# A change to a kernel

A Trainium2 kernel in raw Bass. Each change is traced through the code before it is run; then its result is given, and at the end why.

## The inputs

From the reference program:

~~~python
D_MODEL = 1024
BATCH = 1
SEQ = 512
DEPTH = 1
DEC_BATCH = 1
DEC_SEQ = 1024
PAST_LEN = 128
GRID_W = 64
N_Q_HEADS = 8
N_KV_HEADS = 2
GQA_GROUP = N_Q_HEADS // N_KV_HEADS
HEAD_DIM = 64
ATTN_WIDTH = N_Q_HEADS * HEAD_DIM
KV_WIDTH = N_KV_HEADS * HEAD_DIM
ROPE_THETA = 10000.0
Q_BLOCK = 128
M_HEADS = 4
M_HEAD_DIM = 128
M_WIDTH = M_HEADS * M_HEAD_DIM
M_CHUNK = 64
N_GATE_PRE = 4 * M_HEADS
D_FF = 2816
CONV_W = 3
EPS = 1e-6
IN_SIZES = (ATTN_WIDTH, KV_WIDTH, KV_WIDTH,
            M_WIDTH, M_WIDTH, M_WIDTH, M_WIDTH,
            N_GATE_PRE,
            D_MODEL, D_MODEL)
D_IN = ATTN_WIDTH + 2 * KV_WIDTH + 4 * M_WIDTH + N_GATE_PRE + 2 * D_MODEL
kernel_name = "hybrid_axial_gqa_mlstm_convffn_encoder"
_drawn_inputs = setup_inputs
def setup_inputs(seed: int = 0) -> dict:
    key = jax.random.key(seed)
    ks = jax.random.split(key, 24)
    f32 = jnp.float32
    def w(k, shape, fan_in):
        return jax.random.normal(k, shape, f32) * (fan_in ** -0.5)
    def gain(k, shape):
        return 1.0 + 0.05 * jax.random.normal(k, shape, f32)
    kb = jax.random.split(ks[17], 4)
    fbias = jnp.linspace(3.0, 6.0, M_HEADS, dtype=f32)
    b_if = jnp.concatenate([
        0.1 * jax.random.normal(kb[0], (M_HEADS,), f32),
        fbias + 0.1 * jax.random.normal(kb[1], (M_HEADS,), f32),
        0.1 * jax.random.normal(kb[2], (M_HEADS,), f32),
        fbias + 0.1 * jax.random.normal(kb[3], (M_HEADS,), f32)])
    b_if = jnp.tile(b_if[None], (DEPTH, 1))
    return {
        "x_prompt": jax.random.normal(ks[0], (BATCH, SEQ, D_MODEL), f32),
        "x_sample": jax.random.normal(ks[1], (DEC_BATCH, DEC_SEQ, D_MODEL), f32),
        "norm_mix_pre": gain(ks[2], (DEPTH, D_MODEL)),
        "w_in": w(ks[3], (DEPTH, D_MODEL, D_IN), D_MODEL),
        "b_if": b_if,
        "q_norm": gain(ks[4], (DEPTH, HEAD_DIM)),
        "k_norm": gain(ks[5], (DEPTH, HEAD_DIM)),
        "mlstm_norm": gain(ks[6], (DEPTH, M_WIDTH)),
        "w_attn_o": w(ks[7], (DEPTH, ATTN_WIDTH, D_MODEL), ATTN_WIDTH),
        "w_mlstm_o": w(ks[8], (DEPTH, M_WIDTH, D_MODEL), M_WIDTH),
        "w_out": w(ks[9], (DEPTH, D_MODEL, D_MODEL), D_MODEL),
        "norm_mix_post": gain(ks[10], (DEPTH, D_MODEL)),
        "norm_ffn_pre": gain(ks[11], (DEPTH, D_MODEL)),
        "w_up": w(ks[12], (DEPTH, D_MODEL, 2 * D_FF), D_MODEL),
        "conv_w": w(ks[13], (DEPTH, CONV_W, D_FF), CONV_W),
        "conv_b": 0.01 * jax.random.normal(ks[14], (DEPTH, D_FF), f32),
        "w_down": w(ks[15], (DEPTH, D_FF, D_MODEL), D_FF),
        "norm_ffn_post": gain(ks[16], (DEPTH, D_MODEL)),
    }
def setup_inputs(seed=0):
    import zlib
    import numpy as np
    out = dict(_drawn_inputs(seed))
    spreads = {}
    factors = {'q_norm': 8.0, 'k_norm': 8.0, 'conv_b': 8.0, 'mlstm_norm': 2.683}
    for name, (base, spread) in spreads.items():
        noise = np.random.default_rng([zlib.crc32(name.encode()), seed]).standard_normal(out[name].shape)
        drawn = base * np.exp(spread * noise) if base else spread * noise
        out[name] = __import__('jax').numpy.asarray(drawn.astype(out[name].dtype))
    for name, factor in factors.items():
        out[name] = (out[name] * factor).astype(out[name].dtype)
    return out
~~~

## The kernel

This version passes the check below. Parts that the changes do not touch are left out, as marked.

~~~python
from contextlib import ExitStack
import concourse.bass as bass
from concourse import mybir
F32 = mybir.dt.float32
F32R = mybir.dt.float32r
ACT = mybir.ActivationFunctionType
ALU = mybir.AluOpType
AX_X = mybir.AxisListType.X
P = 128
D = 1024
KD = D // P
SEG_TILES = (4, 8)
NT = sum(SEG_TILES)
TOK = NT * P
CH = 512
NCH = TOK // CH
# ... lines 17 to 22 left out
MH, MD = 4, 128
# ... lines 24 to 32 left out
COL_GA = COL_GATE + N_GATE
# ... lines 34 to 39 stand in the diff
    eng.wait_ge(semaphore, value)
    eng.sem_inc(k.waits_apart, 1)
def mm3(pe, out, w_hi, w_lo, x_hi, x_lo, first, last, **kw):
    pe.matmul(out, w_hi, x_hi, start=first, stop=False, **kw)
    pe.matmul(out, w_lo, x_hi, start=False, stop=False, **kw)
    return pe.matmul(out, w_hi, x_lo, start=False, stop=last, **kw)
def norm_and_qkv(nc, k):
    with ExitStack() as ctx:
        def sb(name, shape, dt=F32):
            return ctx.enter_context(nc.sbuf_tensor(name, shape, dt))
        used = []
# ... lines 51 to 56 stand in the diff
        raw = sb("wqkv_raw", [P, 4, WQ])
# ... lines 58 to 64 left out
        h_hi = [sb(f"h_hi{b}", [P, KD, P], F32R) for b in range(2)]
        h_lo = [sb(f"h_lo{b}", [P, KD, P], F32R) for b in range(2)]
# ... lines 67 to 72 left out
        qk_r = sb("qk_r", [P, NHEADS_QK, HEAD])
# ... lines 74 to 80 stand in the diff
        w_in = [sem(f"qkv_w_in{b}") for b in range(4)]
# ... lines 82 to 85 left out
        h_hi_done, h_lo_done = sem("h_hi_done"), sem("h_lo_done")
        h_out, v_out, qkT_out = ([sem(f"{n}{b}") for b in range(2)] for n in ("h_out", "v_out", "qkT_out"))
# ... lines 88 to 94 left out
        block = ctx.enter_context(nc.Block())
        wv = k.w_in.rearrange("(t p) n -> t p n", p=P)
        tile_of_h = [x.rearrange("(a p) t -> p a t", p=P) for x in (k.h_hi, k.h_lo)]
# ... lines 98 to 103 stand in the diff
                if t >= 2:
# ... lines 105 to 107 left out
            def load_w(kt):
                if kt >= 4:
                    sp.wait_ge(w_split, kt - 3)
                sp.dma_start(raw[:, kt % 4, 0:QKV], wv[kt, :, 0:QKV]).then_inc(w_in[kt % 4], 16)
# ... lines 112 to 119 stand in the diff
                sp.dma_start(k.v_lo[cols(t), :], v_lo[:, t % 2, :].bitcast(F32)).then_inc(v_out[t % 2], 16)
# ... lines 121 to 125 left out
            load_w(0)
            load_x(1)
            for kt in range(1, 4):
                load_w(kt)
# ... lines 130 to 134 left out
            for kt in range(4, KD):
                load_w(kt)
            for t in range(3, NT + 4):
# ... lines 138 to 141 left out
                if 0 <= t - 4 < NT:
# ... lines 143 to 149 stand in the diff
        @block.scalar
        def _(act):
# ... lines 152 to 161 left out
            def keep_hi(t):
                act.wait_ge(x_turned, t + 1)
# ... lines 164 to 170 stand in the diff
                if t:
                    act.wait_ge(qk_summed, t)
                act.activation(qk_sq[:, :, :].rearrange("p h d -> p (h d)"), pQ[:, b, 0:QK],
# ... lines 174 to 176 left out
                act.activation(v_hi[:, b, :], pQ[:, b, QK:QKV], ACT.Copy).then_inc(v_copied, 1)
# ... lines 178 to 181 left out
                act.activation(g_pad[:, b, :].rearrange("p (a d n) -> p d a n", a=2, d=2)[:, :, :, 0:MH],
                               pQ[:, b, QKV:WQ].rearrange("p (d a n) -> p d a n", d=2, a=2),
                               ACT.Copy).then_inc(gates_placed, 1)
# ... lines 185 to 187 left out
            def keep_qkT(t):
# ... lines 189 to 191 left out
                act.activation(qkT_hi[:, t % 2, :, :], pR[:, 0:QK // P, :], ACT.Copy).then_inc(qkT_copied, 1)
                act.activation(k.gates[:, cols(t)], pR[:, QK // P, :], ACT.Copy).then_inc(gates_kept, 1)
            def w_high(kt):
                act.wait_ge(w_in[kt % 4], 32 * (kt // 4 + 1))
                act.activation(wq_hi[:, kt, :], raw[:, kt % 4, :], ACT.Copy).then_inc(w_hi_done, 1)
# ... lines 197 to 208 left out
            for t in range(NT):
# ... lines 210 to 212 left out
                if t + 3 < NT:
# ... lines 214 to 220 stand in the diff
                dve.wait_ge(w_hi_done, kt + 1)
                dve.tensor_tensor(wq_lo[:, kt, :], raw[:, kt % 4, :], wq_hi[:, kt, :].bitcast(F32),
                                  ALU.subtract).then_inc(w_split, 1)
            def scale(t):
# ... lines 225 to 230 left out
                dve.scalar_tensor_tensor(out=xs[:, b, :], in0=x_t[:, b, :], scalar=stat[:, 4 + b:5 + b],
# ... lines 232 to 238 stand in the diff
                dve.wait_ge(qk_squared, t + 1)
# ... lines 240 to 242 left out
                dve.tensor_tensor(v_lo[:, b, :], pQ[:, b, QK:QKV], v_hi[:, b, :].bitcast(F32),
# ... lines 244 to 277 left out
            for t in range(NT):
# ... lines 279 to 281 left out
                if t + 3 < NT:
# ... lines 283 to 289 stand in the diff
            for t in range(NT):
# ... lines 291 to 312 left out
        def _(pe):
            def turn_x(t):
# ... lines 315 to 317 left out
                for kt in range(KD):
                    last = pe.transpose(pT[:, kt, :], xs[:, t % 2, kt * P:(kt + 1) * P], k.ident[:, :])
                last.then_inc(x_turned, 1)
            def project(t):
                b = t % 2
                pe.wait_ge(h_lo_done, t + 1)
                if t >= 2:
                    pe.wait_ge(qk_normed, t - 1)
                    pe.wait_ge(v_split, t - 1)
                    pe.wait_ge(gates_placed, t - 1)
                for c0, c1 in ((0, CH), (CH, WQ)):
# ... lines 329 to 335 stand in the diff
                pe.wait_ge(qk_rot, 2 * t + 2)
# ... lines 337 to 346 left out
            project(0)
# ... lines 348 to 420 stand in the diff
    def keep(self, act, g):
        act.wait_ge(self.product, g + 1)
        if g >= self.OUT:
            act.wait_ge(self.z_out[g % self.OUT], 16 * (g // self.OUT))
# ... lines 425 to 445 stand in the diff
            return ctx.enter_context(nc.sbuf_tensor(name, shape, dt))
        used = []
        def sem(name):
# ... lines 449 to 455 stand in the diff
        NU, NS = len(UNITS), len(STEPS)
        FIRST = [STEPS.index((u, 0)) for u in range(NU)] + [NS]
        LEAD = 4
        PIECES = [[] for _ in range(NS + LEAD)]
        BEGUN = [0]
        for u in range(NU):
            at = range(FIRST[u - 1] - 3, FIRST[u] - 3) if u else range(-LEAD, -LEAD + 1)
            n = 4 * KT[u] // 4
# ... lines 464 to 471 stand in the diff
        ones = sb("att_ones", [P, 2], F32R)
# ... lines 473 to 505 left out
        def slots():
# ... lines 507 to 511 left out
        def ended_before(i):
            return ENDS[i + LEAD - 1] if i > -LEAD else []
# ... lines 514 to 532 left out
        def _(sp):
# ... lines 534 to 546 left out
            def load_v(g, s):
                t = slice(0, SEG_TILES[0]) if s == 0 else slice(SEG_TILES[0], NT)
                for half, src in ((0, k.v_hi), (1, k.v_lo)):
                    sp.dma_start(v_both[:, t, half * H2:(half + 1) * H2].bitcast(F32),
                                 src.rearrange("(t p) d -> p t d", p=P)[:, t, g * H2:(g + 1) * H2]).then_inc(v_in[s], 16)
            def store_a(u):
                g, c, h = UNITS[u]
                sp.wait_ge(normed, u + 1)
# ... lines 555 to 578 stand in the diff
                    if u >= 1 and u + 2 < NU:
                        load_q(u + 2)
                if i == seg1:
# ... lines 582 to 584 left out
                    load_v(1, 0)
# ... lines 586 to 588 left out
                if i == half_way:
                    sp.wait_ge(weighed, half_way)
                    load_v(1, 1)
# ... lines 592 to 611 stand in the diff
        @block.gpsimd
        def _(pool):
# ... lines 614 to 627 left out
        def _(act):
# ... lines 629 to 635 left out
            def keep_hi(i):
# ... lines 637 to 639 left out
                act.activation(p_hi[:, i % 3, :], probs[:, i % 2, :], ACT.Copy).then_inc(hi_done, 1)
            def keep_top(u):
                act.wait_ge(m_turned, u + 1)
                act.wait_ge(q_in[u % 3], 48 * (u // 3 + 1))
                act.activation(q_m[H2:H2 + 1, u % 3, :], pM[H2:H2 + 1, turn_bank(u), :], ACT.Copy).then_inc(m_kept, 1)
            def halve(u):
# ... lines 646 to 648 left out
                act.activation(o_half[:, :], pO[H2:P, :], ACT.Copy).then_inc(halved, 1)
            def gate_parts(n):
# ... lines 651 to 653 left out
                elif n == 1:
                    act.activation(gf[:, :], k.gates[R:2 * R, :], ACT.Identity, bias=bias_f[:, 0:1]).then_inc(g_act, 1)
                elif n == 2:
                    act.wait_ge(g_act, 2)
                    act.activation(t0[:, :], gf[:, :], ACT.Abs).then_inc(g_act, 1)
                elif n == 3:
                    act.wait_ge(g_act, 3)
                    act.activation(t1[:, :], t0[:, :], ACT.Exp, scale=-1.0).then_inc(g_act, 1)
# ... lines 662 to 669 stand in the diff
                if i + 1 >= 0 and i + 1 < NS:
                    keep_hi(i + 1)
                for u in starting(i + 3):
# ... lines 673 to 685 stand in the diff
                    act.activation(k.floor[:, d, n0:n1, :],
# ... lines 687 to 690 left out
        def _(dve):
# ... lines 692 to 751 left out
            def gate_scans(n):
# ... lines 753 to 762 left out
                elif n < 10:
                    dve.wait_ge(g_dve, 6)
                    scan(t0, gi, ALU.max, n - 6)
                elif n == 10:
                    dve.wait_ge(g_dve, 10)
                    dve.tensor_scalar(gf[:, :], t0[:, :], -1.0, None, ALU.mult).then_inc(g_dve, 1)
                elif n == 11:
# ... lines 770 to 772 left out
                dve.memset(dst[:, :], 0.0).then_inc(bias_zero, 1)
# ... lines 774 to 781 stand in the diff
                for u in ending(i - 2):
                    invert(u)
                for u in ending(i - 3):
                    normalise(u)
# ... lines 786 to 793 stand in the diff
                    top(u)
                for u in ending(i):
# ... lines 796 to 803 stand in the diff
                    last = dve.tensor_copy(k.a_col[:, d, n0:n1, :],
                                           gate_banks[0][bank][:, 0:(n1 - n0) * R].rearrange("p (t r) -> p t r", r=R)[:, :, 32 * d:32 * d + MH])
            last.then_inc(g_cols, 1)
# ... lines 807 to 817 stand in the diff
# ... lines 818 to 879 left out
            for i in slots():
                due = DUE[i + LEAD]
# ... lines 882 to 886 left out
                project(due // 3)
                if i + 2 >= 0 and i + 2 < NS:
# ... lines 889 to 893 left out
                half_done = len(PIECES[i + LEAD]) // 2
                for u, p in PIECES[i + LEAD][:half_done]:
                    piece(u, p)
# ... lines 897 to 904 stand in the diff
            turn_gates(t0, gate_banks[1])
    return used
def mlstm(nc, k):
    with ExitStack() as ctx:
        def sb(name, shape, dt=F32):
            return ctx.enter_context(nc.sbuf_tensor(name, shape, dt))
        used = []
# ... lines 912 to 918 stand in the diff
# ... lines 919 to 946 left out
        STEPS = [(c, i) for c in range(NCH) for i in range(*SEG_OF_CHUNK[c])]
        ONE = []
# ... lines 949 to 954 left out
        NS, NI = len(STEPS), len(ONE)
        LAST = [max(m for m, x in enumerate(ONE) if STEPS[x[0]][0] == c) for c in range(NCH)]
        ITEMS = [(n, m) for n in range(MH) for m in range(NI)]
        FIRST = [n * NI + min(m for m, x in enumerate(ONE) if x[0] == s) for n in range(MH) for s in range(NS)]
        DIAG = [x for x, (n, m) in enumerate(ITEMS) if ONE[m][4] is not None]
# ... lines 960 to 962 left out
# ... lines 963 to 970 stand in the diff
            n, m = ITEMS[x]
# ... lines 972 to 978 left out
        def made_ready(x):
            n, m = divmod(x, NI)
# ... lines 981 to 986 left out
        def _(sp):
# ... lines 988 to 994 left out
            def load_neg(j):
                n, c = divmod(j, NCH)
                if n:
                    sp.wait_ge(decayed, last_of(j - NCH) + 1)
                    sp.wait_ge(masked, sum(1 for x in DIAG if x <= last_of(j - NCH)))
                for d in range(2):
                    sp.dma_start(negA[:, d, cut(c)], k.negA[d * MH + n, cut(c)].partition_broadcast(P))\
# ... lines 1002 to 1020 stand in the diff
                        load_qkv(j + 2)
                for j in after(x, 1):
# ... lines 1023 to 1037 stand in the diff
            def mask(y):
                x = DIAG[y]
                n, m = ITEMS[x]
                s, d, _, _, b = ONE[m]
# ... lines 1042 to 1048 left out
            def add_up(x):
                n, m = ITEMS[x]
                s, d, b0, b1, _ = ONE[m]
# ... lines 1052 to 1063 left out
            asked = 0
# ... lines 1065 to 1071 left out
        def _(act):
            def prepare(j):
# ... lines 1074 to 1078 left out
                act.activation(k_hi[:, cut(c)], raw[:, b, 1, :], ACT.Copy, scale=MD ** -0.5).then_inc(hi_qk, 1)
                act.activation(q_hi[:, cut(c)], raw[:, b, 0, :], ACT.Copy).then_inc(hi_qk, 1)
                act.wait_ge(v_turned, j + 1)
                act.activation(v_hi[:, 4 * c:4 * c + 4, :], pV[:, 0, :, :], ACT.Copy).then_inc(v_hi_done, 1)
# ... lines 1083 to 1103 left out
            def keep_hi(x):
                s, d, b0, b1, _ = ONE[ITEMS[x][1]]
# ... lines 1106 to 1108 left out
                act.activation(w_hi[:, x % RING, b0 * P:b1 * P], w_all[:, x % RING, b0 * P:b1 * P],
                               ACT.Copy).then_inc(hi_done, 1)
            def keep_num(j):
                act.wait_ge(weighed, last_of(j) + 1)
                if j:
# ... lines 1114 to 1121 stand in the diff
                    decays(x + 1)
# ... lines 1123 to 1125 left out
                for j in after(x, SUMS):
# ... lines 1127 to 1134 stand in the diff
        @block.vector
        def _(dve):
            def prepare(j):
                n, c = divmod(j, NCH)
# ... lines 1139 to 1141 left out
                tiles = slice(4 * c, 4 * c + 4)
                dve.tensor_scalar(a_head[:, :, tiles], k.a_col[:, :, tiles, n], 1.0, None, ALU.mult).then_inc(a_ready, 1)
# ... lines 1144 to 1152 left out
            def multiply(x):
                n, m = ITEMS[x]
                s, d, b0, b1, _ = ONE[m]
                cols = slice(b0 * P, b1 * P)
                dve.wait_ge(decayed, x + 1)
                dve.wait_ge(scored, NS * n + s + 1)
                dve.tensor_tensor(w_all[:, x % RING, cols], w_all[:, x % RING, cols],
                                  pS[:, (NS * n + s) % 2, cols], ALU.mult).then_inc(multiplied, 1)
            def keep_lo(x):
                s, d, b0, b1, _ = ONE[ITEMS[x][1]]
# ... lines 1163 to 1192 left out
            def divide(j):
                n, c = divmod(j, NCH)
# ... lines 1195 to 1202 left out
                dve.wait_ge(scaled, 2 * j + 2)
# ... lines 1204 to 1211 stand in the diff
                    multiply(x + 1)
                if x < len(ITEMS):
# ... lines 1214 to 1216 left out
                if x < len(ITEMS):
                    for j in made_ready(x):
# ... lines 1219 to 1226 stand in the diff
                    denominators(j)
# ... lines 1228 to 1238 stand in the diff
                pe.wait_ge(raw_in[b], 48 * (j // 2 + 1))
                if j:
                    pe.wait_ge(v_split, j)
                divided = sum(1 for y in range(NCH * MH) if last_of(y) + TURN <= ready_at[j])
# ... lines 1243 to 1247 left out
            def scores(t):
                n, s = divmod(t, NS)
# ... lines 1250 to 1255 left out
            def weigh(x):
                n, m = ITEMS[x]
                s, d, b0, b1, _ = ONE[m]
# ... lines 1259 to 1292 left out
            for x in range(len(ITEMS)):
# ... lines 1294 to 1301 stand in the diff
                for j in after(x, TURN):
                    turn_back(j, sum(1 for r in ready_at.values() if r < x))
# ... lines 1304 to 1310 stand in the diff
                    if FIRST[t] == x and t + 2 < NS * MH:
                        scores(t + 2)
                    weigh(x)
                    project(due // 2)
# ... lines 1315 to 1317 left out
def mlstm_norm(nc, k):
    with ExitStack() as ctx:
        def sb(name, shape, dt=F32):
            return ctx.enter_context(nc.sbuf_tensor(name, shape, dt))
        def sem(name):
            return ctx.enter_context(nc.semaphore(name))
# ... lines 1324 to 1330 left out
        pT = ctx.enter_context(nc.psum_tensor("pNT", [P, 2, NT, P], F32))
# ... lines 1332 to 1338 left out
        def _(sp):
# ... lines 1340 to 1344 left out
            for h in range(MH):
                if h >= 2:
                    sp.wait_ge(gated, h - 1)
                sp.dma_start(sig_o[:, h % 2, :], k.zT[(3 * MH + h) * P:(3 * MH + h + 1) * P, :]).then_inc(o_in[h % 2], 16)
        @block.scalar
        def _(act):
            def m_hi(h):
                act.wait_ge(gated, h + 1)
                act.activation(k.b_hi[:, MH + h, :], mT_st[:, h % 2, :], ACT.Copy).then_inc(m_hi_done, 1)
# ... lines 1354 to 1357 left out
            for h in range(MH):
# ... lines 1359 to 1366 left out
                act.activation(k.b_hi[:, h, :], k.a_T[:, h, :], ACT.Copy).then_inc(a_hi_done, 1)
# ... lines 1368 to 1371 left out
        def _(pool):
# ... lines 1373 to 1379 left out
        def _(dve):
# ... lines 1381 to 1422 left out
        def _(pe):
# ... lines 1424 to 1430 left out
def late_half(nc, k):
    with ExitStack() as ctx:
        def sem(name):
            return ctx.enter_context(nc.semaphore(name))
        X_hi, X_lo = k.b_hi, k.b_lo
        KB = MW // P
        def allocate(stack):
            def sb(name, shape, dt=F32):
                return stack.enter_context(nc.sbuf_tensor(name, shape, dt))
            return sb
        with ExitStack() as first:
# ... lines 1442 to 1454 left out
            row = sb("o_row", [P, D])
# ... lines 1456 to 1459 left out
        sb = allocate(ctx)
# ... lines 1461 to 1471 left out
        with ExitStack() as banks:
# ... lines 1473 to 1475 left out
            pT = banks.enter_context(nc.psum_tensor("pHT", [P, KD, P], F32))
# ... lines 1477 to 1482 left out
        product, mixed, added = sem("b_product"), sem("mixed"), sem("m_added2")
# ... lines 1484 to 1488 left out
        turned, h_hi_done, h_lo_done = sem("h2_turned"), sem("h2_hi_done"), sem("h2_lo_done")
# ... lines 1490 to 1511 left out
        def cols(t):
            return slice(t * P, (t + 1) * P)
# ... lines 1514 to 1522 left out
        def _(sp):
# ... lines 1524 to 1565 left out
            sp.wait_ge(product, MERGED)
# ... lines 1567 to 1628 left out
        def _(act):
# ... lines 1630 to 1650 left out
            def keep_hi(t):
                act.wait_ge(turned, t + 1)
                act.activation(X_hi[:, :, cols(t)], pT[:, :, :], ACT.Copy).then_inc(h_hi_done, 1)
# ... lines 1654 to 1668 left out
            def copy_gate(f):
                for c in range(NCH):
                    act.wait_ge(s.gated, NCH * f + c + 2)
                    act.wait_ge(s.conv_s, 3 * NCH * f + 1)
                    act.activation(gate[:, PAD_AT[c]:PAD_AT[c] + CH], pG[:, c, :], ACT.Copy).then_inc(s.gate_copied, 1)
            def gelus(f):
                for c in range(NCH):
# ... lines 1676 to 1682 left out
                    act.activation(act_hi[:, c * CH:(c + 1) * CH], gelu[:, :], ACT.Copy).then_inc(s.act_h, 1)
# ... lines 1684 to 1696 left out
        def _(dve):
            def split_wb(f):
                dve.wait_ge(wb_in, 32 * (f + 1))
                if f >= 2:
                    dve.wait_ge(product, NCH * (f - 1))
# ... lines 1702 to 1705 left out
            def mix(f, c):
# ... lines 1707 to 1712 left out
                dve.wait_ge(product, at + 1)
# ... lines 1714 to 1724 left out
            def split_m(t):
                dve.wait_ge(m_in[t % 2], 16 * (t // 2 + 1))
                rows = o_raw[:, t % 2, :].rearrange("p (a t) -> p a t", t=P)
                dve.wait_ge(product, MERGED - NCH + t // 4 + 1)
# ... lines 1729 to 1748 left out
            def keep_lo(t):
                dve.wait_ge(h_hi_done, t + 1)
# ... lines 1751 to 1776 left out
            def place(i, odd, j):
                c = 3 * odd + j
                return 6 * i + c, c % 2, 3 * i + c // 2
# ... lines 1780 to 1868 left out
        def _(pe):
            for f in range(KD):
                pe.wait_ge(wb_split, f + 1)
                for c in range(NCH):
# ... lines 1873 to 1880 left out
                    last.then_inc(product, 1)
# ... lines 1882 to 1912 left out
            def ups(f, at_split, w_hi, w_lo, bank, done, free, chunks=range(NCH), shared=False):
                pe.wait_ge(s.wsplit, at_split + 2)
                for c in chunks:
# ... lines 1916 to 1921 left out
                    last.then_inc(done, 1)
# ... lines 1923 to 1966 left out
class Loops:
    def __init__(self, ctx, nc):
        def sem(name):
            return ctx.enter_context(nc.semaphore(name))
        self.raw_in = [sem(f"ffn_in{b}") for b in range(2)]
        self.whi, self.wsplit = sem("ffn_whi"), sem("ffn_wsplit")
        self.gated, self.gate_copied, self.vald, self.downed = (sem("gate_done"), sem("gate_copied"),
                                                                sem("val_done"), sem("down_done"))
        self.conv_s, self.gelu_done, self.act_f32 = sem("conv_steps"), sem("gelu_done"), sem("act_f32")
        self.act_h, self.act_l, self.summed = sem("act_h"), sem("act_l"), sem("y_summed")
# ... lines 1977 to 1982 left out
def clear(nc, semaphores):
    with nc.Block() as block:
        @block.gpsimd
        def _(pool):
            for s in semaphores:
                pool.sem_clear(s)
def constants(nc, k):
    made = k.made
    with nc.Block() as block:
        @block.gpsimd
        def _(pool):
# ... lines 1994 to 2005 left out
def encoder_block(nc, x, norm_mix_pre, w_in, b_if, q_norm, k_norm, mlstm_norm_w, w_attn_o, w_mlstm_o, w_out,
# ... lines 2007 to 2012 left out
    def scratch(name, shape, dt=F32):
# ... lines 2014 to 2016 left out
    k.h_hi, k.h_lo = (scratch(f"hT_{s}_scratch", (D, TOK)) for s in ("hi", "lo"))
    k.aT = scratch("aT_scratch", (MW, TOK))
    k.zT = scratch("zT_scratch", (4 * MW + 2 * D, TOK))
    k.negA = scratch("negA_scratch", (2 * MH, TOK))
    k.mergedT, k.x1 = scratch("mergedT_scratch", (D, TOK)), scratch("x1_scratch", (TOK, D))
    with ExitStack() as ctx:
        def sb(stack, name, shape, dt=F32):
            return stack.enter_context(nc.sbuf_tensor(name, shape, dt))
        k.ident, k.mask = sb(ctx, "ident", [P, P]), sb(ctx, "mask", [P, 2, P])
        k.eps, k.one = sb(ctx, "eps", [P, 1]), sb(ctx, "one", [P, 1])
        k.made = ctx.enter_context(nc.semaphore("constants_made"))
        k.waits_apart = ctx.enter_context(nc.semaphore("waits_apart"))
        constants(nc, k)
# ... lines 2030 to 2035 stand in the diff
# ... lines 2036 to 2072 left out
~~~

## The check

Each version is built for the chip and then run in the instruction-level simulator with its race detector on. The run must end, and the outputs must be finite and agree with the reference within bounds. A version can fail by a data race, a semaphore race, a deadlock, NaN or inf, wrong values, a read of memory that it has not written, or a refusal by the build. The simulator fills memory that was never written with NaN and refuses most reads of bytes that still belong to an earlier tile.

## Change 1, to the kernel above

~~~diff
--- before.py
+++ after.py
@@ -34,6 +34,7 @@
 Q_SCALE = HEAD ** -0.5
 NEG = -1.0e30
 SEG_OF_CHUNK = [(0, 4), (4, 12), (4, 12)]
+A_GROUPS = 4
 def ring(i, c):
     return 2 * i + c, c % 2, i + c // 2
 def wait_apart(eng, k, semaphore, value):
@@ -51,6 +52,7 @@
         def sem(name):
             used.append(ctx.enter_context(nc.semaphore(name)))
             return used[-1]
+        fill = k.fill
         WQ = QKV + N_GATE
         wq_hi = sb("wqkv_hi", [P, KD, WQ], F32R)
         wq_lo = sb("wqkv_lo", [P, KD, WQ], F32R)
@@ -74,7 +76,9 @@
         qkT_hi, qkT_lo = (sb(f"qkT_{s}", [P, 2, QK // P, P], F32R) for s in ("hi", "lo"))
         stat = sb("stat", [P, 8])
         qstat = sb("qstat", [P, 4, NHEADS_QK])
-        pT = ctx.enter_context(nc.psum_tensor("pT", [P, KD, P], F32))
+        pT2 = ctx.enter_context(nc.psum_tensor("pT", [P, 2, CH], F32))
+        pT = pT2[:, :, :].rearrange("p b (a t) -> p (b a) t", t=P)
+        fill.pZ = pT2
         pQ = ctx.enter_context(nc.psum_tensor("pQ", [P, 2, D], F32))
         pR = ctx.enter_context(nc.psum_tensor("pR", [P, KD, P], F32))
         gain_in, const_in = sem("mix_gain_in"), sem("const_in")
@@ -98,6 +102,10 @@
         tile_of_qk = [x.rearrange("(a p) t -> p a t", p=P) for x in (k.qk_hi, k.qk_lo)]
         def cols(t):
             return slice(t * P, (t + 1) * P)
+        def h_tile(t):
+            if t < CH // P:
+                return fill.h_hi[:, 0:KD, cols(t)], fill.h_lo[:, 0:KD, cols(t)]
+            return h_hi[t % 2][:, :, :], h_lo[t % 2][:, :, :]
         @block.sync
         def _(sp):
             def load_x(t):
@@ -112,8 +120,8 @@
                 sp.dma_start(raw[:, kt % 4, QKV:WQ], wv[kt, :, COL_GATE:COL_GATE + N_GATE]).then_inc(w_in[kt % 4], 16)
             def store_h(t):
                 sp.wait_ge(h_lo_done, t + 1)
-                sp.dma_start(tile_of_h[0][:, :, cols(t)], h_hi[t % 2][:, :, :].bitcast(F32)).then_inc(h_out[t % 2], 16)
-                sp.dma_start(tile_of_h[1][:, :, cols(t)], h_lo[t % 2][:, :, :].bitcast(F32)).then_inc(h_out[t % 2], 16)
+                sp.dma_start(tile_of_h[0][:, :, cols(t)], h_tile(t)[0].bitcast(F32)).then_inc(h_out[t % 2], 16)
+                sp.dma_start(tile_of_h[1][:, :, cols(t)], h_tile(t)[1].bitcast(F32)).then_inc(h_out[t % 2], 16)
             def store_v(t):
                 sp.wait_ge(v_split, t + 1)
                 sp.dma_start(k.v_hi[cols(t), :], v_hi[:, t % 2, :].bitcast(F32)).then_inc(v_out[t % 2], 16)
@@ -143,7 +151,14 @@
                     store_v(t - 4)
                 if 0 <= t - 5 < NT:
                     store_qk(t - 5)
+                if t in (5, 7, 9, 11):
+                    fill.load_w(sp, (t - 5) // 2)
+            fill.load_w(sp, 4)
+            fill.store(sp, 0)
             store_qk(NT - 1)
+            for g in range(1, A_GROUPS):
+                fill.load_w(sp, g + 4)
+                fill.store(sp, g)
             for done in (h_out, v_out, qkT_out):
                 for b in range(2):
                     sp.wait_ge(done[b], 32 * (NT // 2))
@@ -164,7 +179,7 @@
                 if t >= 2:
                     act.wait_ge(qkv_done, t - 1)
                     act.wait_ge(h_out[t % 2], 32 * (t // 2))
-                act.activation(h_hi[t % 2][:, :, :], pT[:, :, :], ACT.Copy).then_inc(h_hi_done, 1)
+                act.activation(h_tile(t)[0], pT, ACT.Copy).then_inc(h_hi_done, 1)
             def qk_stats(t):
                 b = t % 2
                 act.wait_ge(qkv_done, t + 1)
@@ -214,7 +229,14 @@
                     statistics(t + 3)
                 if t:
                     keep_qkT(t - 1)
+                if t in (6, 8):
+                    fill.high(act, (t - 6) // 2)
+            fill.keep(act, 0)
+            fill.high(act, 2)
             keep_qkT(NT - 1)
+            for g in range(1, A_GROUPS):
+                fill.keep(act, g)
+                fill.high(act, g + 2)
         @block.vector
         def _(dve):
             def split_w(kt):
@@ -232,7 +254,7 @@
                                          in1=gain[:, :], op0=ALU.mult, op1=ALU.mult).then_inc(x_scaled, 1)
             def keep_lo(t):
                 dve.wait_ge(h_hi_done, t + 1)
-                dve.tensor_tensor(h_lo[t % 2][:, :, :], pT[:, :, :], h_hi[t % 2][:, :, :].bitcast(F32),
+                dve.tensor_tensor(h_tile(t)[1], pT, h_tile(t)[0].bitcast(F32),
                                   ALU.subtract).then_inc(h_lo_done, 1)
             def qk_norm(t):
                 b = t % 2
@@ -283,7 +305,12 @@
                     scale(t + 3)
                 if t:
                     keep_qk_lo(t - 1)
+                if t in (6, 8):
+                    fill.low(dve, (t - 6) // 2)
+            fill.low(dve, 2)
             keep_qk_lo(NT - 1)
+            for g in range(1, A_GROUPS):
+                fill.low(dve, g + 2)
         @block.gpsimd
         def _(pool):
             pool.wait_ge(const_in, 64)
@@ -329,7 +356,7 @@
                     for kt in range(KD):
                         if not t:
                             pe.wait_ge(w_split, kt + 1)
-                        last = mm3(pe, pQ[:, b, c0:c1], h_hi[b][:, kt, :], h_lo[b][:, kt, :],
+                        last = mm3(pe, pQ[:, b, c0:c1], h_tile(t)[0][:, kt, :], h_tile(t)[1][:, kt, :],
                                    wq_hi[:, kt, c0:c1], wq_lo[:, kt, c0:c1], kt == 0, kt == KD - 1)
                 last.then_inc(qkv_done, 1)
             def turn_qk(t):
@@ -348,73 +375,93 @@
             for t in range(NT):
                 if t + 2 < NT:
                     turn_x(t + 2)
+                if t == NT - 1:
+                    fill.run(pe, KD)
                 if t:
                     turn_qk(t - 1)
                 if t + 1 < NT:
                     project(t + 1)
+            fill.run(pe, 2 * KD)
             turn_qk(NT - 1)
+            fill.run(pe, KD * A_GROUPS - fill.begun)
     return used
-def units_by_slot(n, slots):
-    return [(i + 1) * n // slots - i * n // slots for i in range(slots)]
+def units_by_slot(n, slots, front=0):
+    out = [(i + 1) * (n - front) // slots - i * (n - front) // slots for i in range(slots)]
+    out[0] += front
+    return out
 class Projection:
-    RAW, OUT = 2, 4
-    def __init__(self, nc, ctx, sem, k, tag, tiles, slots):
+    RAW, OUT, SLOTS, PASS = 2, 4, 10, 16
+    def __init__(self, nc, ctx, k):
         def sb(name, shape, dt=F32):
-            return ctx.enter_context(nc.sbuf_tensor(name + tag, shape, dt))
-        self.k, self.tiles, self.slots = k, tiles, slots
-        self.groups = NCH * len(tiles)
-        self.units = KD * self.groups
+            return ctx.enter_context(nc.sbuf_tensor(name, shape, dt))
+        def sem(name):
+            return ctx.enter_context(nc.semaphore(name))
+        self.k, self.slots, self.pZ, self.begun, self.asked = k, self.SLOTS, None, 0, self.KEPT
+        self.groups = 2 * NCH * self.PASS
         self.raw = sb("win_raw", [P, 2, KD, P])
         self.w_hi, self.w_lo = sb("win_hi", [P, 2, KD, P], F32R), sb("win_lo", [P, 2, KD, P], F32R)
-        self.h_hi, self.h_lo = sb("hT_hi", [P, slots, CH], F32R), sb("hT_lo", [P, slots, CH], F32R)
+        self.h_hi, self.h_lo = sb("hT_hi", [P, self.slots, CH], F32R), sb("hT_lo", [P, self.slots, CH], F32R)
         self.z_st = sb("z_st", [P, self.OUT, CH])
-        self.pZ = ctx.enter_context(nc.psum_tensor("pZ" + tag, [P, 2, CH], F32))
         self.w_in, self.z_out = [sem(f"win_in{b}") for b in range(2)], [sem(f"z_out{b}") for b in range(self.OUT)]
-        self.h_in = [sem(f"hT_in{b}") for b in range(slots)]
+        self.h_in = [sem(f"hT_in{b}") for b in range(self.slots)]
         self.hi_done, self.split = sem("win_hi_done"), sem("win_split")
         self.product, self.kept, self.h_free = sem("z_product"), sem("z_kept"), sem("hT_free")
-    def ends(self, units):
-        out, done = [], 0
+    KEPT = KD
+    def ends(self, start, units):
+        out, done = [], start
         for n in units:
             out.append(list(range(done // KD, (done + n) // KD)))
             done += n
         return out
+    def place(self, g):
+        cc, i = divmod(g, self.PASS)
+        return cc, cc // NCH * self.PASS + i
     def frees(self, j):
-        c, kt = divmod(j - self.slots, KD)
-        return KD * ((c + 1) * len(self.tiles) - 1) + kt
+        cc, kt = divmod(j - self.slots, KD)
+        return KD * ((cc + 1) * self.PASS - 1) + kt
     def load_w(self, sp, g):
-        tile = self.tiles[g % len(self.tiles)]
+        if g >= self.groups:
+            return
+        _, tile = self.place(g)
         col = COL_GA + (tile - 4 * MH) * P if tile >= 4 * MH else COL_M + tile * P
         if g >= 2:
             sp.wait_ge(self.split, g - 1)
         sp.dma_start(self.raw[:, g % 2], self.k.w_in.rearrange("(t p) n -> p t n", p=P)[:, :, col:col + P])\
           .then_inc(self.w_in[g % 2], 16)
     def load_h(self, sp, j):
-        c, kt = divmod(j, KD)
-        s = j % self.slots
+        cc, kt = divmod(j, KD)
+        c, s = cc % NCH, j % self.slots
         if j >= self.slots:
             c0, kt0 = divmod(j - self.slots, KD)
             if kt0 == KD - 1:
-                sp.wait_ge(self.product, (c0 + 1) * len(self.tiles))
+                sp.wait_ge(self.product, (c0 + 1) * self.PASS)
             else:
                 sp.wait_ge(self.h_free, (KD - 1) * c0 + kt0 + 1)
         for x, dst in ((self.k.h_hi, self.h_hi), (self.k.h_lo, self.h_lo)):
             sp.dma_start(dst[:, s, :].bitcast(F32), x[kt * P:(kt + 1) * P, c * CH:(c + 1) * CH]).then_inc(self.h_in[s], 16)
+    def load_ready(self, sp, done):
+        while self.asked < 2 * NCH * KD and (self.asked < self.slots or self.frees(self.asked) < done):
+            self.load_h(sp, self.asked)
+            self.asked += 1
     def store(self, sp, g):
-        c, i = divmod(g, len(self.tiles))
-        row = self.tiles[i] * P
+        cc, tile = self.place(g)
+        c = cc % NCH
         sp.wait_ge(self.kept, g + 1)
-        sp.dma_start(self.k.zT[row:row + P, c * CH:(c + 1) * CH], self.z_st[:, g % self.OUT, :])\
+        sp.dma_start(self.k.zT[tile * P:(tile + 1) * P, c * CH:(c + 1) * CH], self.z_st[:, g % self.OUT, :])\
           .then_inc(self.z_out[g % self.OUT], 16)
-    def wait_stores(self, sp):
+    def wait_stores(self, sp, groups):
         for b in range(self.OUT):
-            sp.wait_ge(self.z_out[b], 16 * len(range(b, self.groups, self.OUT)))
+            sp.wait_ge(self.z_out[b], 16 * len(range(b, groups, self.OUT)))
     def high(self, act, g):
+        if g >= self.groups:
+            return
         act.wait_ge(self.w_in[g % 2], 16 * (g // 2 + 1))
         if g >= 2:
             act.wait_ge(self.product, g - 1)
         act.activation(self.w_hi[:, g % 2], self.raw[:, g % 2], ACT.Copy).then_inc(self.hi_done, 1)
     def low(self, dve, g):
+        if g >= self.groups:
+            return
         dve.wait_ge(self.hi_done, g + 1)
         dve.tensor_tensor(self.w_lo[:, g % 2], self.raw[:, g % 2], self.w_hi[:, g % 2].bitcast(F32),
                           ALU.subtract).then_inc(self.split, 1)
@@ -425,21 +472,25 @@
         act.activation(self.z_st[:, g % self.OUT, :], self.pZ[:, g % 2, :], ACT.Copy).then_inc(self.kept, 1)
     def unit(self, pe, x):
         g, kt = divmod(x, KD)
-        c, i = divmod(g, len(self.tiles))
-        b, j = g % 2, KD * c + kt
+        cc, i = divmod(g, self.PASS)
+        b, j = g % 2, KD * cc + kt
         s = j % self.slots
         if kt == 0:
             pe.wait_ge(self.split, g + 1)
             if g >= 2:
                 pe.wait_ge(self.kept, g - 1)
-        if i == 0:
-            pe.wait_ge(self.h_in[s], 32 * (j // self.slots + 1))
+        if i == 0 and j >= self.KEPT:
+            pe.wait_ge(self.h_in[s], 32 * (j // self.slots + (0 if s < self.KEPT else 1)))
         done = mm3(pe, self.pZ[:, b, :], self.w_hi[:, b, kt, :], self.w_lo[:, b, kt, :],
                    self.h_hi[:, s, :], self.h_lo[:, s, :], kt == 0, kt == KD - 1)
         if kt == KD - 1:
             done.then_inc(self.product, 1)
-        elif i == len(self.tiles) - 1:
+        elif i == self.PASS - 1:
             done.then_inc(self.h_free, 1)
+    def run(self, pe, n):
+        for x in range(self.begun, self.begun + n):
+            self.unit(pe, x)
+        self.begun += n
 def attention(nc, k):
     with ExitStack() as ctx:
         def sb(name, shape, dt=F32):
@@ -449,7 +500,8 @@
             used.append(ctx.enter_context(nc.semaphore(name)))
             return used[-1]
         H2 = HEAD
-        fill = Projection(nc, ctx, sem, k, "_a", list(range(4 * MH)), 12)
+        fill = k.fill
+        fill.pZ = ctx.enter_context(nc.psum_tensor("pZ_a", [P, 2, CH], F32))
         UNITS = [(g, c, NQ // NKV * g + j) for g in range(NKV) for c in range(NCH) for j in range(NQ // NKV)]
         KT = [SEG_OF_CHUNK[c][1] - SEG_OF_CHUNK[c][0] for _, c, _ in UNITS]
         STEPS = [(u, s) for u in range(len(UNITS)) for s in range(KT[u] // 2)]
@@ -464,8 +516,9 @@
             for i, slot in enumerate(at):
                 PIECES[slot + LEAD] += [(u, p) for p in range(n * i // len(at), n * (i + 1) // len(at))]
             BEGUN.append(BEGUN[-1] + n)
-        DUE = units_by_slot(fill.units, NS + LEAD)
-        ENDS = fill.ends(DUE)
+        START, LAST_PART = KD * A_GROUPS, (4, 8, 6)
+        DUE = units_by_slot(fill.groups // 2 * KD - START, NS + LEAD, front=6)
+        ENDS = fill.ends(START, DUE + [sum(LAST_PART)])
         q_st, q_m = sb("q_stack", [P, 3, CH], F32R), sb("q_max", [P, 3, CH], F32R)
         k_st, k_m = sb("k_stack", [P, TOK], F32R), sb("k_low", [P, TOK], F32R)
         v_both = sb("v_both", [P, NT, 2 * H2], F32R)
@@ -555,24 +608,16 @@
                 sp.dma_start(k.aT[h * H2:(h + 1) * H2, c * CH:(c + 1) * CH], o_out[:, u % 2, :]).then_inc(a_out[u % 2], 16)
             load_q(0)
             load_k(0, 0)
-            fill.load_w(sp, 0)
-            for j in range(KD):
-                fill.load_h(sp, j)
             load_q(1)
-            fill.load_w(sp, 1)
+            load_v(0, 0)
+            fill.load_ready(sp, START)
             load_q(2)
-            load_v(0, 0)
             load_k(0, 1)
             load_v(0, 1)
-            for j in range(KD, fill.slots):
-                fill.load_h(sp, j)
             sp.wait_ge(bias_zero, 2)
             for q, g, dst in ((0, 0, bias_i), (0, 1, bias_f), (1, 2, bias_i), (1, 3, bias_f)):
                 sp.dma_start(dst[32 * q:32 * q + MH, :],
                              k.b_if[g * MH:(g + 1) * MH].rearrange("(p a) -> p a", a=1)).then_inc(bias_in, 16)
-            fill.load_w(sp, 2)
-            fill.load_w(sp, 3)
-            asked = fill.slots
             seg1, half_way = FIRST[NQ // NKV], FIRST[NU // 2]
             for i in slots():
                 for u in starting(i + 2):
@@ -592,20 +637,22 @@
                 for u in ending(i - 3):
                     store_a(u)
                 for g in ended_before(i):
-                    if g + 4 < fill.groups:
-                        fill.load_w(sp, g + 4)
+                    fill.load_w(sp, g + 4)
                     fill.store(sp, g)
-                while asked < KD * NCH and fill.frees(asked) < sum(DUE[:i + LEAD]):
-                    fill.load_h(sp, asked)
-                    asked += 1
+                fill.load_ready(sp, START + sum(DUE[:i + LEAD]))
                 if i == SCANS_FROM + 2 * 12:
                     sp.wait_ge(g_dve, 11)
                     for d in range(2):
                         sp.dma_start(k.negA[d * MH:(d + 1) * MH, :], gf[32 * d:32 * d + MH, :]).then_inc(scans_out, 16)
             for g in ended_before(NS):
+                fill.load_w(sp, g + 4)
                 fill.store(sp, g)
+            fill.load_ready(sp, START + sum(DUE))
             store_a(NU - 1)
-            fill.wait_stores(sp)
+            for g in ENDS[-1]:
+                fill.load_w(sp, g + 4)
+                fill.store(sp, g)
+            fill.wait_stores(sp, fill.groups // 2)
             for b in range(2):
                 sp.wait_ge(a_out[b], 16 * (NU // 2))
             sp.wait_ge(scans_out, 32)
@@ -662,8 +709,6 @@
                 elif n == 4:
                     act.wait_ge(g_act, 4)
                     act.activation(t0[:, :], t1[:, :], ACT.Ln, bias=k.one[0:R, 0:1]).then_inc(g_act, 1)
-            for g in range(2):
-                fill.high(act, g)
             for i in slots():
                 if i + 1 >= 0 and i + 1 < NS:
                     exp(i + 1)
@@ -673,13 +718,13 @@
                     keep_top(u)
                 for g in ended_before(i):
                     fill.keep(act, g)
-                    if g + 2 < fill.groups:
-                        fill.high(act, g + 2)
+                    fill.high(act, g + 2)
                 for u in ending(i):
                     halve(u)
                 gate_parts(i - 4)
-            for g in ended_before(NS):
+            for g in (*ended_before(NS), *ENDS[-1]):
                 fill.keep(act, g)
+                fill.high(act, g + 2)
             act.wait_ge(g_turned, 2)
             for bank, n0, n1 in halves:
                 for d in range(2):
@@ -774,8 +819,6 @@
             dve.memset(tops[:, :, :], 0.0).then_inc(fixed_v, 1)
             dve.memset(g_ones[:, :], 1.0).then_inc(fixed_v, 1)
             dve.wait_ge(fixed_v, 2)
-            for g in range(2):
-                fill.low(dve, g)
             for i in slots():
                 if i + 1 >= 0 and i + 1 < NS:
                     keep_lo(i + 1)
@@ -786,8 +829,7 @@
                 for u in ending(i):
                     fold(u)
                 for g in ended_before(i):
-                    if g + 2 < fill.groups:
-                        fill.low(dve, g + 2)
+                    fill.low(dve, g + 2)
                 for u, p in PIECES[i + LEAD]:
                     reduce(u, p)
                 for u in starting(i + 4):
@@ -796,8 +838,12 @@
                     add_halves(u)
                 if i >= SCANS_FROM and (i - SCANS_FROM) % 2 == 0:
                     gate_scans((i - SCANS_FROM) // 2)
+            for g in ended_before(NS):
+                fill.low(dve, g + 2)
             invert(NU - 1)
             normalise(NU - 1)
+            for g in ENDS[-1]:
+                fill.low(dve, g + 2)
             dve.wait_ge(g_turned, 1)
             for bank, n0, n1 in halves:
                 for d in range(2):
@@ -807,11 +853,8 @@
             dve.wait_ge(g_cols, 1)
         @block.tensor
         def _(pe):
-            done = [0]
             def project(n):
-                for x in range(done[0], done[0] + n):
-                    fill.unit(pe, x)
-                done[0] += n
+                fill.run(pe, n)
             def piece(u, p):
                 g, c, h = UNITS[u]
                 n = KT[u] // 4
@@ -897,8 +940,11 @@
                 project(due // 3)
                 for u, p in PIECES[i + LEAD][half_done:]:
                     piece(u, p)
+            project(LAST_PART[0])
             sums(NU - 1)
+            project(LAST_PART[1])
             turn_inverse(NU - 1)
+            project(LAST_PART[2])
             pe.wait_ge(exped, 2 * NS)
             pe.wait_ge(g_dve, 12)
             turn_gates(gi, gate_banks[0])
@@ -912,7 +958,8 @@
         def sem(name):
             used.append(ctx.enter_context(nc.semaphore(name)))
             return used[-1]
-        fill = Projection(nc, ctx, sem, k, "_m", list(range(4 * MH, 4 * MH + 2 * KD)), 10)
+        fill = k.fill
+        fill.pZ = ctx.enter_context(nc.psum_tensor("pZ_m", [P, 2, CH], F32))
         RING, MRING = 3, 4
         raw = sb("m_raw", [P, 2, 3, CH])
         negA = sb("negA_rows", [P, 2, TOK])
@@ -963,8 +1010,9 @@
         FIRST_WAY = {}
         for x, (n, m) in enumerate(ITEMS):
             FIRST_WAY.setdefault((NCH * n + STEPS[ONE[m][0]][0], ONE[m][1]), x)
-        DUE = units_by_slot(fill.units, len(ITEMS))
-        ENDS = fill.ends(DUE)
+        START = fill.begun
+        DUE = units_by_slot(fill.groups * KD - START, len(ITEMS), front=10)
+        ENDS = fill.ends(START, DUE)
         def cut(c):
             return slice(c * CH, (c + 1) * CH)
         def chunk(x):
@@ -1002,19 +1050,11 @@
                       .then_inc(neg_in[c], 16)
             load_qkv(0)
             load_neg(0)
-            fill.load_w(sp, 0)
-            for j in range(KD):
-                fill.load_h(sp, j)
-            fill.load_w(sp, 1)
             load_qkv(1)
             load_neg(1)
             load_neg(2)
             load_qkv(2)
-            for j in range(KD, fill.slots):
-                fill.load_h(sp, j)
-            fill.load_w(sp, 2)
-            fill.load_w(sp, 3)
-            asked = fill.slots
+            fill.load_ready(sp, START)
             for x in range(len(ITEMS)):
                 for j in made_ready(x):
                     if 3 <= j + 2 < NCH * MH:
@@ -1023,15 +1063,12 @@
                     if j + NCH < NCH * MH:
                         load_neg(j + NCH)
                 for g in ENDS[x - 1] if x else ():
-                    if g + 4 < fill.groups:
-                        fill.load_w(sp, g + 4)
+                    fill.load_w(sp, g + 4)
                     fill.store(sp, g)
-                while asked < KD * NCH and fill.frees(asked) < sum(DUE[:x]):
-                    fill.load_h(sp, asked)
-                    asked += 1
+                fill.load_ready(sp, START + sum(DUE[:x]))
             for g in ENDS[-1]:
                 fill.store(sp, g)
-            fill.wait_stores(sp)
+            fill.wait_stores(sp, fill.groups)
         @block.gpsimd
         def _(pool):
             pool.memset(ones[:, :].bitcast(F32), 1.0).then_inc(fixed, 1)
@@ -1114,8 +1151,6 @@
                     act.wait_ge(h_turned, j)
                 act.activation(num[:, 0, :], pN[:, 0, :], ACT.Copy).then_inc(copied_f, 1)
             prepare(0)
-            for g in range(2):
-                fill.high(act, g)
             decays(0)
             for x in range(len(ITEMS)):
                 if x + 1 < len(ITEMS):
@@ -1127,8 +1162,7 @@
                     keep_num(j)
                 for g in ENDS[x - 1] if x else ():
                     fill.keep(act, g)
-                    if g + 2 < fill.groups:
-                        fill.high(act, g + 2)
+                    fill.high(act, g + 2)
             for g in ENDS[-1]:
                 fill.keep(act, g)
             keep_num(NCH * MH - 1)
@@ -1204,8 +1238,6 @@
                 dve.tensor_tensor(k.h_sum[:, 4 * c:4 * c + 4, n, :], part[:, 0, :, :], part[:, 1, :, :],
                                   ALU.add).then_inc(added, 1)
             prepare(0)
-            for g in range(2):
-                fill.low(dve, g)
             multiply(0)
             for x in range(len(ITEMS) + TAIL):
                 if x + 1 < len(ITEMS):
@@ -1219,8 +1251,7 @@
                         prepare(j)
                 if 0 < x < len(ITEMS):
                     for g in ENDS[x - 1]:
-                        if g + 2 < fill.groups:
-                            fill.low(dve, g + 2)
+                        fill.low(dve, g + 2)
                 for j in after(x, SUMS):
                     split_sums(j)
                 for j in after(x, DENOMINATOR):
@@ -1228,11 +1259,8 @@
             dve.wait_ge(added, NCH * MH)
         @block.tensor
         def _(pe):
-            done = [0]
             def project(n):
-                for x in range(done[0], done[0] + n):
-                    fill.unit(pe, x)
-                done[0] += n
+                fill.run(pe, n)
             def prepare(j):
                 n, c = divmod(j, NCH)
                 b = j % 2
@@ -1294,8 +1322,9 @@
                 for j in made_ready(x):
                     ready_at[j] = x
             pe.wait_ge(fixed, 1)
+            project(DUE[0] - 6)
             prepare(0)
-            project(2)
+            project(6)
             scores(0)
             scores(1)
             for x in range(len(ITEMS) + TAIL):
@@ -1304,7 +1333,7 @@
                 if x < len(ITEMS):
                     for j in made_ready(x):
                         prepare(j)
-                    due = sum(DUE[:x + 1]) - done[0]
+                    due = START + sum(DUE[:x + 1]) - fill.begun
                     project(due - due // 2)
                     n, m = ITEMS[x]
                     t = NS * n + ONE[m][0]
@@ -2030,6 +2059,7 @@
         with ExitStack() as mix:
             k.a_col = sb(mix, "a_col", [P, 2, NT, MH])
             k.floor = sb(mix, "floor", [P, 2, NT, MH])
+            k.fill = Projection(nc, mix, k)
             with ExitStack() as proj:
                 k.gates = sb(proj, "gates", [P, TOK])
                 clear(nc, norm_and_qkv(nc, k))
~~~

### Trace

1. Hunks in order.
 - `A_GROUPS = 4`; `fill = k.fill` in `norm_and_qkv`.
 - `pT` becomes a view of `pT2` [P, 2, CH], 4 KiB per partition, two banks; `fill.pZ = pT2`.
 - `h_tile(t)`: tiles 0 to 3 live in `fill.h_hi/h_lo[:, 0:KD, cols(t)]`, later ones in the `h_hi[t % 2]` ring; `store_h`, `keep_hi`, `keep_lo` and `project` use it.
 - SP, ACT, DVE and PE each gain fill calls for groups 0 to 3, with loads up to 7.
 - `Projection` is one object with semaphores outside `used`, 96 groups, 10 h slots and PASS 16.
 - `attention` and `mlstm` take `k.fill`, rebind `pZ`, and start at START. Prologue loads, highs and lows are removed.
 - `k.fill` is allocated in `mix`, before `proj`.

2. Group arithmetic. `groups = 2*3*16 = 96`, half is 48. `place(g)`: cc = g // 16; tile = (cc // 3)*16 + g % 16. Groups 0 to 47 give tiles 0 to 15 over chunks 0 to 2; groups 48 to 95 give tiles 16 to 31. `zT` has 4*512 + 2048 = 4096 rows, or 32 tiles. All are covered once.

3. Early weight pipeline. SP loads g = 0, 1, 2, 3 at t = 5, 7, 9, 11; g = 2 waits `split >= 1`, g = 3 waits `split >= 2`. ACT `high(0)` and `high(1)` come after t = 6 and 8, and DVE `low` likewise. SP at t = 9 blocks until low(0), which runs in DVE's t = 6 iteration. That iteration needs x tiles up to about t + 3 = 9. Does SP load x(9) before its t = 9 block? SP's loop runs `range(3, NT + 4)` with stores at t - 4, t - 5, so its loads presumably run as x(t) at iteration t, before the added lines. The load line itself is left out. If x(9) is issued at the top of iteration 9, DVE's t = 6 iteration can finish. At t = 11, `split >= 2` needs DVE's t = 8 iteration, which does `scale(11)`, and x(11) has been issued. It closes on that reading.
 Store waits there: `store_v(7)` at t = 11 needs DVE iteration 7, and is earlier.

4. PE order. `turn_x(t + 2)` writes `pT` until t = 9, for tile 11. At t = 11, `fill.run(pe, 8)` is group 0, writing `pZ[:, 0]`, the first bank of `pT2`. It must follow the last readers, `keep_hi(11)` on ACT and `keep_lo(11)` on DVE. `project(11)` was issued at t = 10 and begins `pe.wait_ge(h_lo_done, t + 1)`, value 12. `keep_lo(11)` waits for `h_hi_done >= 12`. Both readers are finished before PE passes. Bank reuse is ordered.

5. Group 0 reads `fill.h_hi[:, 0..7, :]` over all four tiles. `if i == 0 and j >= self.KEPT` skips the DMA wait; the tiles were written by ACT and DVE for t = 0 to 3, with PE having waited `h_lo_done >= 12`. Layout: `h_tile` gives [P, KD, P], with kt row and token column, and chunk 0 is tokens 0 to 511. That matches `load_h`, which reads rows kt*P of scratch. Good.

6. Next, PE at t = 11 waits `split >= 1` from low(0): DVE iteration 6. Does anything in DVE or ACT before that need PE past t = 11? No. Then `turn_qk(10)`, then `run(16)` for groups 1 and 2. Group 1 needs split 2 (DVE t = 8). Group 2 needs `split >= 3`, `kept >= 1`. low(2) follows DVE's loop and needs high(2); ACT does `keep(0)` then `high(2)` after its loop; high(2) waits `w_in[0] >= 32` and `product >= 1`. ACT's t = 11 iteration does `qk_stats(11)` and `keep_qkT(10)`, the latter needing `turn_qk(10)`, already issued by PE. DVE's t = 11 iteration does `keep_qk_lo(10)`. Rotation for tile 11 (Pool, the left-out section) precedes `turn_qk(11)`, which PE runs after groups 1 and 2. No cycle.
 Group 2 writes bank 0 after kept 1; group 3 in bank 1 waits `kept >= 2`, `split >= 4`. ACT: keep(0), high(2), keep_qkT(11), keep(1), high(3). keep_qkT(11) needs turn_qk(11), issued after group 2. Then group 3 waits for keep(1), fine. DVE: low(2), keep_qk_lo(11), low(3), low(4), low(5).

7. SP tail: `load_w(4)` waits `split >= 3`, then `store(0)`, `store_qk(11)`, then load_w(5), store(1), load_w(6), store(2), load_w(7), store(3). load_w(5) needs split 4 and load_w(6) needs split 5, from low(4), whose high(4) is ACT's g = 2 trip, `product >= 3`. load_w(7) needs split 6: low(5), high(5), product 4. All occur within this block. In the end: hi_done 6, split 6, product 4, kept 4, loads 0 to 7 issued. `keep` at g >= 4 waits on `z_out`; stores 0 to 3 have been issued.
 At the block's end the loads 6, 7 and z stores may be in flight, on semaphores outside `used`, so no clear touches them. Their buffers lie in `mix`, so no freed memory is involved.

8. Banks across phases. `pZ_a` may overlay other phase 1 banks; PE group 3's product was kept by ACT before the block ended. The attention's first group is 4, with `split >= 5`, `kept >= 3`; parity bank 0. It is a fresh tensor.

9. h slots. Slots 0 to 7 hold chunk 0; `asked` starts at 8. `load_ready(START = 32)`: j = 8, 9 go to slots 8, 9 with no wait. j = 10: `frees(10)` = 8*15 + 0 = 120, awaited later through `h_free >= 1`. PE wait for j = 8: s = 8, value 32*(0 + 1) = 32. j = 10, s = 0: 32*(1 + 0) = 32, the first DMA on slot 0. j = 18, s = 8: 64. All right. `h_free` increments for kt 0 to 6 in each last group, 7 per pass: (KD-1)*c0 + kt0 + 1. Correct. Phase 2 reads of scratch follow phase 1's `h_out` waits of 32*6, which cover every tile.

10. h ring in phase 1: `keep_hi` waits `qkv_done >= t - 1`, `h_out` of t - 2, unchanged. Tile 4 uses `h_hi[0]` first; waits are merely conservative. `keep_lo` writing has the same cover through `h_hi_done`.

11. Attention totals: DUE sums to 48*8 - 32 - ... `fill.groups // 2 * KD - START` = 352; LAST_PART sums to 18. So the section reaches unit 384 + 18 = 402. `ends(32, DUE + [18])`: the last entry yields groups 48, 49 (384 to 402 // 8 = 50). `begun` ends at 402. START in `mlstm` is `fill.begun`; block functions run while the program is traced, the PE function last, so 402 is set before `mlstm` is built. Inside attention and phase 1 no other engine uses `begun`.

12. Attention tail. `ENDS` has NS + 5 entries; `ended_before(NS)` is ENDS[NS + 3], the last DUE slot, and ENDS[-1] is the extra. Groups 48, 49: loads reach g + 4 = 53, highs 51, lows 51. Units 384 onward are cc = 3, j = 24..31, chunk 0 again. `load_ready(START + 352 = 384)`: frees(33) = 8*(3*16 - 1) + kt: j = 33 maps to j - 10 = 23, cc 2, kt 7, 383 < 384. So j to 33 is loaded. Group 48 uses 24 to 31, present. SP order: load_w(g+4), store(g), load_ready, store_a, load 52, store 48.
 PE tail: project(4), sums, project(8), turn_inverse, project(6). Group 49 in project(8)+(6): 4+8 = 12 units, so group 48 ends in the second part and group 49 at 16, within the third; it waits `split >= 50`. DVE: `for g in ended_before(NS): low(g+2)` precedes `invert(NU-1)`. If the last DUE slot ends group 47, low(49) comes there, needing high(49) and product 48. PE reaches product 48 before the tail. Group 48 needs low(48), from group 46's ending, earlier. Then `invert(NU-1)` needs `sums`, after project(4), which needs split 49 and kept 47, with its h slots loaded earlier. No cycle.

13. `wait_stores(sp, 48)` waits z_out[b] for 12 stores each: 192. Stores 48, 49 raise z_out[0], z_out[1] to 208 too, on a shared semaphore: a wait of 192 with a 13th store to the same bank in flight. `store(48)` is issued only after `kept >= 49`, and `keep(48)` waits `z_out[0] >= 16*12 = 192`. So the first twelve landed before the thirteenth was issued; the wait is met already and no partial count can pass it. `z_out[1]` by keep(49) alike. The other two banks have only twelve.

14. Mlstm start: unit 402 is group 50, kt 2. `project(DUE[0] - 6)` then `prepare(0)`, `project(6)`, so DUE[0] is at least 10 and both are positive. Group 50 began in attention: 16 units for 48, 49 and two, kt 0 and 1, were written to attention's `pZ_a[:, 0]`.

15. That split is decisive unless 18 is truly spilling: LAST_PART 4 + 8 + 6 = 18; 384 + 18 = 402 = 8*50 + 2. Group 50's kt 0, 1 accumulate in `pZ_a`, and kt 2 continues with `start=False` in `pZ_m`. The PSUM address is the same only if `pZ_a` and `pZ_m` get the same banks. DUE's own sum must be checked: `units_by_slot(352, NS+LEAD, front=6)` gives sum (n - front) = 346, plus 6 = 352. The total stands, so group 50 is two units in.

16. Can the addresses match? `pZ_a` is the first PSUM tensor in attention and `pZ_m` the first in `mlstm` on the printed lines; each earlier stack is released. Allocation before them, in the outer scope, is SBUF and semaphores only on the printed lines. A stack allocator then places both at bank 0. The partial sum and its bits persist: the Trainium skill's PSUM page says data and bits stay. Between, attention's tail writes other tensors' banks. `front=10` and LAST_PART look chosen for this carry. Would the written-bits tracking object? Bytes written in `pZ_a` are the same physical bytes, if no reset happens on release.

17. In `mlstm` the wait for kt 0 is skipped for group 50, having been done in attention: split 51, kept 49. The weights of group 50, buffer 0, are intact: high(52) waits `product >= 51`. Keep(50) reads `pZ_m[:, 0]` after product 51. Group 51 goes to bank 1, kept 50 done.

18. SBUF. The old per-phase projection was already in attention with 12 slots; now 10 slots sit under phase 1 as well: 8 raw + 16 weights + 40 h + 8 z = 72 KiB added to phase 1. Visible phase 1 buffers: `wq_hi/lo` about 2*8*784*4 = 49 KiB, raw 12.25 KiB, h ring 16 KiB, qkT 10 KiB or so, gates 6 KiB, x tiles and others unseen. About 100 to 140 KiB plus 72 approaches 208 and may pass it; the total cannot be formed. `mlstm_norm` also runs perhaps under `mix`; unseen.

19. Forecast: orderings close throughout. The riskiest access is group 50's continuation in `pZ_m` of a sum begun in `pZ_a`; it holds by both being first PSUM allocations of their sections. A pass is likelier than a fault, with wrong values or a refused read next if the banks differ.

Verdict before the run: it passes the check (chance of passing: 66 in 100).

### Result

The version read memory that it had not written, or went out of bounds.

~~~text
RuntimeError: Attempt to read data for psum tensor pZ_m (id: 9) accessed memory that's potentially conflicting with
  - pZ_a (line 504, 
~~~

## Trying a fix

Steps 14 and 15 found the split: `LAST_PART` ends at 402 units, so group 50 writes kt 0 and 1 in `pZ_a`, then continues in `pZ_m`. The message, cut after `line 504`, refuses that read of `pZ_a`'s bytes. Every group must end before its PSUM tensor changes.

~~~diff
--- before.py
+++ after.py
@@ -517,5 +517,5 @@
                 PIECES[slot + LEAD] += [(u, p) for p in range(n * i // len(at), n * (i + 1) // len(at))]
             BEGUN.append(BEGUN[-1] + n)
-        START, LAST_PART = KD * A_GROUPS, (4, 8, 6)
+        START, LAST_PART = KD * A_GROUPS, (4, 8, 4)
         DUE = units_by_slot(fill.groups // 2 * KD - START, NS + LEAD, front=6)
         ENDS = fill.ends(START, DUE + [sum(LAST_PART)])
~~~

The tail now has 16 units, so `begun` is 384 + 16 = 400 and groups 48 and 49 end in attention. Group 50 opens in `pZ_m` with kt 0 and `start=True`, its weights split earlier. `ENDS[-1]` still names 48 and 49. The `mlstm` total becomes 368, and its slots follow from `START`. Phase 1 already stops at 32. The residual risk is a shifted wait in the unprinted pacing, or a later fault that the refused read hid. Chance of passing: 86 in 100.

The patched version passed the check.

The run confirms that ending the tail on a group boundary clears the refused read; the patched version was not run on a chip. The patch cures the fault: group 50 now starts and ends in `pZ_m`. Two units leave the attention tail for `mlstm`, and the early projection otherwise stays. One PSUM tensor allocated after `norm_and_qkv` and held over both sections would be another place; no run tested it.

## Why change 1 failed

The rule comes from the check: most reads are refused where the bytes still belong to an earlier tile. Before the change each section built its own `Projection` and ran all its units in its own `pZ`, so no sum crossed.

The harm on a chip is unclear. The Trainium skill's PSUM page says data and written bits persist; the sum would survive at one address with no write between.

The trace in hindsight. Steps 15 and 16 reached the place. Step 16 then assumed that equal addresses suffice, asked "Would the written-bits tracking object?", and answered only that the bytes are the same physical ones, "if no reset happens on release". The check's own sentence on bytes that still belong to an earlier tile decides it: `pZ_a` and `pZ_m` are two `nc.psum_tensor` allocations in two `ExitStack`s. Reading `front=10` and `LAST_PART` as chosen for this carry was a guess from appearance; the 2 left over from 402 divided by 8 was the warning.

Step 19 repeated the assumption that being first in each section suffices, and tied a refused read to banks that differ; the message reports conflicting memory of the two tensors. Step 11 was true but incomplete: its 50 counts finished groups, and the two leftover units passed unremarked until step 14. Step 12 places group 49's end at 16, before the third part's last two units, which are the stray ones.

To carry over. When a running unit counter is carried across sections that rebind its PSUM tensor, check that each section's unit total ends on a multiple of the accumulation group's length, here `KD`; this checker refuses a sum continued through a newly allocated tensor even if the bank is the same.
